# A change to a kernel

A Trainium2 kernel in raw Bass. Each change is traced through the code before it is run; then its result is given, and at the end why.

## The inputs

From the reference program:

~~~python
D_MODEL = 1024
BATCH = 1
SEQ = 256
DEPTH = 1
DEC_BATCH = 1
DEC_SEQ = 64
PAST_LEN = 128
CHUNK = 64
GLA_HEADS = 4
GLA_DK = D_MODEL // 2 // GLA_HEADS
GLA_DV = D_MODEL // GLA_HEADS
GLA_RANK = 16
GLA_GATE_NORM = 16.0
GLA_NORM_EPS = 1e-5
RWKV_HEAD = 64
RWKV_DIM = D_MODEL
RWKV_HEADS = RWKV_DIM // RWKV_HEAD
RWKV_W_RANK = 64
RWKV_A_RANK = 64
RWKV_G_RANK = 128
RWKV_GN_EPS = 64e-5
SSM_INNER = 2 * D_MODEL
SSM_HEADDIM = 64
SSM_HEADS = SSM_INNER // SSM_HEADDIM
SSM_GROUPS = 4
SSM_STATE = 128
SSM_CONV = 4
SSM_CONV_DIM = SSM_INNER + 2 * SSM_GROUPS * SSM_STATE
SSM_NORM_EPS = 1e-5
N_EXPERTS = 64
TOP_K = 8
N_EXPERT_GROUPS = 8
TOPK_GROUPS = 4
D_EXPERT = D_MODEL // 4
D_SHARED = D_EXPERT
ROUTED_SCALE = 2.5
MOE_BLOCK = 256
DN_ALPHA = (2.0 * DEPTH) ** 0.25
DN_BETA = (8.0 * DEPTH) ** -0.25
LN_EPS = 1e-5
N_GATE = 3 * D_MODEL
GLA_PROJ = 2 * GLA_HEADS * GLA_DK + 2 * GLA_HEADS * GLA_DV + GLA_RANK
SSM_PROJ = SSM_INNER + SSM_CONV_DIM + SSM_HEADS
~~~

The reference program's inputs, by name, type and shape:

~~~text
x_prompt: float32 [1, 256, 1024]
x_sample: float32 [1, 64, 1024]
state_gla: float32 [1, 1, 4, 128, 256]
state_rwkv: float32 [1, 1, 16, 64, 64]
state_rwkv_shift: float32 [1, 1, 1, 3328]
state_ssm: float32 [1, 1, 32, 64, 128]
state_ssm_conv: float32 [1, 1, 3, 3072]
ln_in_g: float32 [1024]
ln_in_b: float32 [1024]
w_in: float32 [1, 1024, 14640]
gla_wa2: float32 [1, 16, 512]
gla_ba: float32 [1, 512]
gla_norm_g: float32 [1, 256]
gla_wo: float32 [1, 1024, 1024]
rwkv_mu: float32 [1, 3328]
rwkv_w0: float32 [1, 1024]
rwkv_w2: float32 [1, 64, 1024]
rwkv_a0: float32 [1, 1024]
rwkv_a2: float32 [1, 64, 1024]
rwkv_g2: float32 [1, 128, 1024]
rwkv_k_k: float32 [1, 1024]
rwkv_k_a: float32 [1, 1024]
rwkv_r_k: float32 [1, 16, 64]
rwkv_ln_g: float32 [1, 1024]
rwkv_ln_b: float32 [1, 1024]
rwkv_wo: float32 [1, 1024, 1024]
ssm_conv_w: float32 [1, 4, 3072]
ssm_conv_b: float32 [1, 3072]
ssm_dt_bias: float32 [1, 32]
ssm_a_log: float32 [1, 32]
ssm_d: float32 [1, 32]
ssm_norm_g: float32 [1, 2048]
ssm_wo: float32 [1, 2048, 1024]
w_out: float32 [1, 1024, 1024]
ln1_g: float32 [1, 1024]
ln1_b: float32 [1, 1024]
w_router: float32 [1, 1024, 64]
router_bias: float32 [1, 64]
exp_w1: float32 [1, 64, 1024, 256]
exp_w3: float32 [1, 64, 1024, 256]
exp_w2: float32 [1, 64, 256, 1024]
sh_w1: float32 [1, 1024, 256]
sh_w3: float32 [1, 1024, 256]
sh_w2: float32 [1, 256, 1024]
ln2_g: float32 [1, 1024]
ln2_b: float32 [1, 1024]
~~~

## The kernel

This version passes the check below. Parts that the changes do not touch are left out, as marked.

~~~python
import concourse.bass as bass
from concourse import mybir
from contextlib import ExitStack
FP32 = mybir.dt.float32
I32 = mybir.dt.int32
ALU = mybir.AluOpType
ACT = mybir.ActivationFunctionType
AX = mybir.AxisListType
D = 1024
KT = D // 128
NTOK = 320
TT3 = 3
# ... lines 13 to 36 left out
V_BA, V_GNG, V_CW, V_CB, V_SNG, V_DSK, V_DTB, V_ALOG, V_TOK8 = 82, 86, 88, 184, 208, 224, 240, 241, 242
NV = 245
C_ID, C_ONE, C_BLK, C_M2, C_ML, C_E, C_RST, C_LH, C_PM, C_SEL, C_TRI, C_IOTA = (
    0, 128, 256, 384, 512, 576, 640, 1152, 1280, 1296, 1328, 1456)
NC = 1456 + NTOK
DECAY = 0.6065306597126334
GLA_SCALE = 128 ** -0.5
ALPHA = 2.0 ** 0.25
NE, TOPK, NG, DE = 64, 8, 8, 256
CAP = 64
# ... lines 47 to 54 left out
def hybrid_layer(nc, io):
    ctx = ExitStack()
    with ctx:
        sems = {}
        def sem(name):
            if name not in sems:
                sems[name] = ctx.enter_context(nc.semaphore(name))
            return sems[name]
        ut = nc.dram_tensor("projected", (NT, 128, NCH, CW), FP32, kind="Internal").ap()
        slots = nc.dram_tensor("expert_rows", (SLOTS, D), FP32, kind="Internal").ap()
        PS = ctx.enter_context(nc.psum_tensor("PS", [128, 8, 512], FP32))
        def sb(name, *shape):
            return ctx.enter_context(nc.sbuf_tensor(name, [128, *shape], FP32))
        CON = sb("constants", NC)
        VEC = sb("feature_vectors", NV)
        HISTS = sb("history", NT, 2, HIST)
        H0 = sb("h0", TT3, D)
        H0T = sb("h0T", KT, NTOK)
        REGION = sb("region", 53100 - (NC + NV + NT * 6 + TT3 * D + KT * NTOK))
        ID, ONE, BLK = (CON[:, c:c + 128] for c in (C_ID, C_ONE, C_BLK))
        M2, ML, E = CON[:, C_M2:C_M2 + 128], CON[:, C_ML:C_ML + 64], CON[:, C_E:C_E + 64]
        LH, PM, SEL, TRI = (CON[:, a:a + n] for a, n in ((C_LH, 128), (C_PM, 16), (C_SEL, 32), (C_TRI, 128)))
# ... lines 77 to 82 left out
        def take(*shape):
            n = size(shape)
            v = REGION[:, at[0]:at[0] + n]
            at[0] += n
            return shaped(v, *shape)
        def shaped(v, *shape):
            names = "abcd"[:len(shape)]
            if len(shape) <= 1:
                return v
            return v.rearrange(f"p ({' '.join(names)}) -> p {' '.join(names)}",
                               **{k: s for k, s in zip(names[1:], shape[1:])})
        def vec(a, n, w):
            return VEC[:, a:a + n].unsqueeze(2).to_broadcast([128, n, w])
        def over(ap, n, m, w):
            return ap.unsqueeze(1).to_broadcast([128, n, w])
        def head(ap, h):
            return ap[64 * h:64 * h + 64]
        def half(ap, h):
            return ap[64 * h:64 * h + 64, :, 64 * h:64 * h + 64]
        def bank(b, *shape, n=512):
            return shaped(PS[:, b, 0:n], *shape)
        def split(b, o=0):
            return lambda j: shaped(PS[:, b + j // 4, o:o + 256], 4, L)[:, j % 4]
# ... lines 106 to 109 left out
        def banks(b, k, *shape):
            v = PS[:, b:b + k, :].rearrange("p b n -> p (b n)")
            return shaped(v, *shape)
        WR = take(RING, KT, 128)
        STG = take(RING, NCH, CW)
        OT = take(32, NTOK)
        mixer_base = at[0]
        USS = take(2, 26, L)
        LOW, GS = take(L), take(L)
        (WS, AS, CS, GP, G, GI, KK, SQ, K2, KA, TA, BQ, BV, YS) = (take(8, L) for _ in range(14))
        AR = take(8, 2, L)
        BIN, KIN, BTOK, KTOK, TT = (take(8, L) for _ in range(5))
        VS, XS, SAS, SS = (take(8, L) for _ in range(4))
        PSK, PSI = take(2, 8, L), take(2, 8, L)
        SB, SK = take(8, 2, L), take(8, 2, L)
        PTT = take(8, 2, L)
        SHO, GLAST, GSL = take(2, 26), take(8), take(L)
        GATE, BVL, RN, ZERO = take(8, L), take(8, L), take(8, L), take(D)
        CV, CVO = take(RING, NCH, L), take(2, 24, HIST)
# ... lines 129 to 131 left out
        XC, UM, UZ = take(24, L), take(L), take(16, L)
        XS_, XD = take(16, L), take(16, L)
        XDT, XET = take(16, L), take(16, L)
        BT2, CT, BTM, CBM = take(4, 2, L), take(4, L), take(4, 128), take(4, L)
        T1, AB, LB, DT, AC, SELL = take(L), take(L), take(L), take(L), take(L), take(32)
        DAL, NA = take(80), take(1)
        DTS, ACS, ALS, EL = DAL[:, 0:16], DAL[:, 16:32], DAL[:, 32:48], DAL[:, 48:80]
        RD, SEG, EBC, YO, YC, SN = take(16, L), take(16, L), take(16, L), take(16, L), take(16, L), take(2048)
        RG = take(4, L)
# ... lines 141 to 143 left out
        UG, UA, WA2 = take(24, L), take(L), take(512)
        T4, AB4, LB4, CS4, EG, EI, EE, QD, KI, KE, RG4 = (take(4, L) for _ in range(11))
        VT, KET, SCT, SG, O8, SQO, RR = take(4, 128), take(2, 128), take(2, L), take(4, 256), take(8, L), take(8, L), take(8, L)
        mixer_end = max(at[0], 24576)
        at[0] = mixer_base
        GT = take(24, NCH, L)
        GTF = GT.rearrange("p t c w -> p t (c w)")
        slot = [[REGION[:, (2 * r + i) * 6144:(2 * r + i) * 6144 + 6144] for i in range(2)] for r in range(3)]
        W13 = [[v[:, 0:4096] for v in pair] for pair in slot]
        W2 = [[v[:, 4096:6144] for v in pair] for pair in slot]
        ROWS = [shaped(REGION[:, (24576 if k < 3 else 0) + k % 3 * 4096:][:, 0:4096], 4, D) for k in range(6)]
        assert mixer_base + 24 * NTOK <= mixer_end
        at[0] = mixer_end
        MG, MTMP, WOUT = take(8, NTOK), take(2, NTOK), take(KT, D)
        assert at[0] <= 36864
        at[0] = 36864
        OH, XE, Y, ACC = take(2, 3, 128), take(KT, 128), take(2, D), take(3, D)
        PLACE, INFO, SIL, GA = take(3, NE), take(3, 2 * NE), take(256), take(2)
        TKI, BN2, MV2, RS2, NM2 = take(2), take(3, 2, 6), take(3, 2), take(3), take(3)
        CNT, FLAGW = take(1), take(1)
        BN1, MV1, RS1 = BN2, MV2, RS2
        assert at[0] <= REGION.shape[1], at[0]
# ... lines 166 to 175 stand in the diff
        IDX = ctx.enter_context(nc.sbuf_tensor("row_index", [128, 2], I32))
        FLAG = ctx.enter_context(nc.sbuf_tensor("overflow", [128, 1], I32))
        SKIP = 4096
        def fold_rows(e, rw):
            e.tensor_tensor(rw[:, 0:2], rw[:, 0:2], rw[:, 2:4], ALU.add)
            e.drain()
            e.tensor_tensor(rw[:, 0], rw[:, 0], rw[:, 1], ALU.add)
            return e.drain()
        def sum_rows(e, k, cols):
            t, w = k // 2, 128 if k < 4 else 64
            rw = ROWS[k][0:w, :, cols]
            fold_rows(e, rw)
            e.tensor_tensor(ACC[0:w, t, cols], ACC[0:w, t, cols], rw[:, 0], ALU.add)
# ... lines 189 to 196 left out
        LNB = shaped(REGION[:, mixer_base:mixer_base + 2 * D], 2, D)
        BN = shaped(REGION[:, mixer_base + 2 * D:mixer_base + 2 * D + 36], 3, 2, 6)
        MV = shaped(REGION[:, mixer_base + 2 * D + 36:mixer_base + 2 * D + 42], 3, 2)
        RS = REGION[:, mixer_base + 2 * D + 42:mixer_base + 2 * D + 45]
        GBR = REGION[0:16, mixer_base + 2 * D + 48:mixer_base + 2 * D + 176]
        GB = REGION[:, mixer_base + 2 * D + 176:mixer_base + 2 * D + 192]
        EVICTED = 2 * TT3 - 1
# ... lines 204 to 209 left out
        def _(sp):
            x = io['x'].rearrange("t p d -> p t d")
            sp.dma_start(H0[:, 0, :], x[:, 0, :]).then_inc(sem("x_first"), 16)
            sp.dma_start(ID, io['consts'][:, C_ID:C_ID + 128]).then_inc(sem("ident_in"), 16)
            sp.dma_start(GBR, io['lnv'][0:2, :].rearrange("r (k f) -> (r k) f", f=128)).then_inc(sem("ident_in"), 16)
            sp.dma_start(H0[:, 1:, :], x[:, 1:, :]).then_inc(sem("x_rest"), 16)
# ... lines 216 to 222 left out
            sp.dma_start(CON[:, 128:], io['consts'][:, 128:]).then_inc(sem("consts_in"), 16)
            sp.dma_start(VEC[:, :], io['vecs']).then_inc(sem("vectors_in"), 16)
            sp.dma_start(HISTS[:, :, :, :], io['hist']).then_inc(sem("vectors_in"), 16)
            for k in range(2):
                sp.dma_start(LNB[:, k, :], io['lnv'][k:k + 1, :].to_broadcast([128, D])).then_inc(sem("ln_in"), 16)
# ... lines 228 to 340 left out
            for k in range(2):
                sp.dma_start(LN1[:, k, :], io['lnv'][2 + k:3 + k, :].to_broadcast([128, D])).then_inc(sem("ln_in"), 16)
# ... lines 343 to 361 left out
            sp.dma_start(WOUT, io['w_out']).then_inc(sem("w_out_in"), 16)
# ... lines 363 to 369 left out
            sp.dma_start(WRT, io['w_router']).then_inc(sem("router_in"), 16)
            sp.dma_start(RB, io['router_bias'].to_broadcast([128, NE])).then_inc(sem("router_in"), 16)
            sp.wait_ge(sem("merged"), 8)
            sp.dma_start(slot[1][1], io['moe_w'][NE, :, :]).then_inc(sem("shared_in"), 16)
            def up_weights(e, r, i):
                sp.dma_start(W13[r][i], io['moe_w'][e, :, 0:4096]).then_inc(sem(f"weights_in{r}"), 16)
            def down_weights(e, r, i):
                sp.dma_start(W2[r][i], io['moe_w'][e, :, 4096:6144]).then_inc(sem(DOWN_IN[r]), 16)
            for e in (0, 1, 2, 4, 5, 3):
                if e == 4:
                    sp.wait_ge(sem("w_out_done"), TT3)
# ... lines 381 to 384 left out
            for k in range(2):
                sp.dma_start(LN2[:, k, :], io['lnv'][4 + k:5 + k, :].to_broadcast([128, D])).then_inc(sem("ln_in"), 16)
# ... lines 387 to 405 left out
            for h in range(2):
                sp.dma_start(head(ROWS[4], h), rows[:, 4 * h:4 * h + 4, :]).then_inc(sem("halves_in"), 16)
# ... lines 408 to 421 left out
            for t in range(TT3):
# ... lines 423 to 427 left out
                sp.dma_start(io['out_y'][t, 0:w], ACC[0:w, t, :]).then_inc(sem("y_out"), 16)
            sp.wait_ge(sem("y_out"), 16 * TT3)
        @block.tensor
        def _(pe):
# ... lines 432 to 441 left out
            for t in range(TT3):
                w = 128 if t < 2 else 64
                pe.wait_ge(sem("h_ready"), t + 1)
                for k in range(KT):
                    last = turned(bank(2 * t + k // 4, 4, 128)[:, k % 4], H0[:, t, k * 128:k * 128 + 128], ID)
                last.then_inc(sem("h_turned"), 1)
            pe.wait_ge(sem("h0T_ready"), EVICTED)
# ... lines 449 to 578 left out
            def ssm(c):
# ... lines 580 to 622 left out
                w = banks(0, 4, 2, 16, L)
                for g in range(4):
                    for h in range(2):
                        last = mm(w[:, h, 4 * g:4 * g + 4], head(BTM, h)[:, g], head(XET, h)[:, 4 * g:4 * g + 4], **full)
# ... lines 627 to 641 left out
            def gla(c):
# ... lines 643 to 648 left out
                for j in range(4):
                    for q in range(2):
                        o = j * 128 + 64 * q
                        last = mm(head(bank(0, 4, L, n=256)[:, j], q), WA2[:, o:o + 64], UA, **full)
                last.then_inc(sem("gl_pre"), 1)
                for a in range(4):
                    for g in range(2):
                        last = mm(head(bank(1, 4, 128)[:, a], g), UG[:, 8 + 4 * g + a], ID, **full)
# ... lines 657 to 664 left out
                for a in range(2):
                    for g in range(2):
                        last = mm(head(bank(0, 2, L, n=128)[:, a], g), KI[:, 2 * g + a], QD[:, 2 * g + a], **full)
                for a in range(2):
                    for g in range(2):
                        last = mm(head(bank(3, 2, 128, n=256)[:, a], g), KE[:, 2 * g + a], ID, **full)
# ... lines 671 to 673 left out
                for j in range(8):
                    for q in range(2):
                        o = (j % 2) * 128 + 64 * q
                        mm(head(bank(4 + j // 4, 4, L, n=256)[:, j % 4], q), SG[:, j // 2, o:o + 64], QD[:, j // 2],
# ... lines 678 to 680 left out
                for a in range(4):
                    for x in range(2):
                        for g in range(2):
                            q = x ^ g
                            last = mm(head(bank(4 + g, 4, L, n=256)[:, a], q), head(VT[:, a], g)[:, 64 * q:64 * q + 64],
                                      head(SCT[:, a // 2], g), start=False, stop=True, skip_group_check=True)
                last.then_inc(sem("mixed"), 1)
                w = banks(1, 2, 4, 256)
                for a in range(2):
                    for g in range(2):
                        last = mm(w[:, 2 * g + a], head(KET[:, a], g), head(VT[:, 2 * a:2 * a + 2], g), **full)
# ... lines 692 to 703 left out
            def merge_part(d, q, b):
                pe.wait_ge(sem(f"weights_in{q}"), d * 16 + 16 * ((NT + RING - 1 - q) // RING + 1))
                for k in range(KT):
                    last = mm(PS[:, b, 0:NTOK], WR[:, q, k, :], OT[:, 8 * q + k, :],
                              start=(k == 0 and q < 3), stop=(k == KT - 1 and q != 2))
# ... lines 709 to 713 left out
            def merge_step(d, p):
                pe.wait_ge(sem("merged"), d)
                for q in STEP_ORDER:
                    merge_part(d + (q != 1), q, (MERGE_BANKS[p] if q == 1 else MERGE_BANKS[1 - p])[q])
            merge_part(0, 1, 1)
            merge_part(1, 3, 4)
            for q in STEP_ORDER:
                merge_part(1 + (q != 1), q, MERGE_BANKS[q == 1][q])
            with pe.Fori(1, 3) as d2:
                for p in range(2):
# ... lines 724 to 763 stand in the diff
                for u in range(t + 1):
                    last = mm(PS[:, 3, t * NE:t * NE + NE], TRI if u == t else ONE, CHO[:, u, :], start=(u == 0), stop=(u == t))
            for u in range(TT3):
                last = mm(PS[:, 3, 192:192 + NE], ONE, CHO[:, u, :], start=(u == 0), stop=(u == TT3 - 1))
            last.then_inc(sem("places"), 1)
# ... lines 769 to 783 stand in the diff
                if h == 0:
                    pe.wait_ge(sem("onehot"), n + 1)
                    pe.wait_ge(sem("x_left"), n + 1)
                for k in range(4):
                    for t in range(2):
                        last = mm(bank(h, 4, 128)[:, k], H0[:, t, (4 * h + k) * 128:(4 * h + k) * 128 + 128], OH[:, p, t, :],
                                  start=(h == 0 and k == 0 and t == 0), stop=(h == 1), skip_group_check=True)
                if h == 0:
                    for k in range(4):
                        for g in range(2):
                            last = mm(bank(g, 4, 128)[:, k], head(H0, g)[:, 2, (4 * g + k) * 128:(4 * g + k) * 128 + 128],
                                      head(OH, g)[:, p, 2, :], start=(g == 1 and k == 0), stop=(g == 0), skip_group_check=True)
                    last.then_inc(sem("x_half"), 1)
                else:
                    if more:
                        for t in range(TT3):
                            last = mm(PS[:, 4, 0:4], OH[:, p, t, :], INFO[:, t, bass.ds(m * 4, 4)], start=(t == 0), stop=(t == TT3 - 1))
                    else:
                        for i in range(2):
                            for t in range(TT3):
                                last = mm(PS[tiles(i), 4, 0:2], OH[:, p, t, tiles(i)], INFO[:, t, 4 * m + 2 * i:4 * m + 2 * i + 2],
                                          start=(t == 0), stop=(t == TT3 - 1))
                    if not sent:
                        for i in range(2):
                            for t in range(TT3):
                                w = 128 if t < 2 else 64
                                last = mm(PS[tiles(i), 4, 2:3], OH[0:w, p, t, tiles(i)], VEC[0:w, V_TOK8 + t:V_TOK8 + t + 1],
                                          start=(t == 0), stop=(t == TT3 - 1))
                    last.then_inc(sem("x_done"), 1)
            def hidden(n, r, loads):
# ... lines 814 to 816 left out
                for k in range(KT):
                    for i in range(2):
                        last = mm(PS[tiles(i), 2, :], XE[:, k, tiles(i)], W13[r][i][:, k * 512:k * 512 + 512],
                                  start=(k == 0), stop=(k == KT - 1))
# ... lines 821 to 835 left out
                                      W2[r][i][:, f * D + h * 512:f * D + h * 512 + 512], start=(f == 0), stop=(f == 1))
                last.then_inc(sem("pair_done"), 1)
            back = ((0, 1), (4, 7), (2, 3))
            def combine(t, p, first=False, last=False):
                w = 128 if t < 2 else 64
                for h in range(2):
# ... lines 842 to 849 stand in the diff
                turn(n)
                gather(n + 1, n + 1, (n + 1) % 2, 1, n + 1 < SENT)
                down(n, n % 3, n // 3 + 1)
            n = NP - 1
            hidden(n, n % 3, n // 3 + 1)
            pe.wait_ge(sem("turned_back"), 2)
# ... lines 856 to 873 left out
            with pe.If(more > 0):
                pe.wait_ge(sem("added"), TT3)
                with pe.Fori(0, NP) as m:
                    for b in range(NBLK - 1):
                        n = m * (NBLK - 1) + (NP + b)
                        for h in range(2):
                            gather(n, m, b % 2, h, True, True)
# ... lines 881 to 884 left out
        def _(act):
            def a_(out, in_, f, **kw):
                return nc.scalar.activation(out, in_, f, **kw)
            def root(x, asked, n, done):
                act.wait_ge(sem(asked), n)
                a_(x, x, ACT.Sqrt)
                act.drain().then_inc(sem(done), 1)
            for t in range(TT3):
                root(RS[:, t:t + 1], "ln_var", t + 1, "ln_rstd")
            for t in range(TT3):
                w = 128 if t < 2 else 64
                act.wait_ge(sem("h_turned"), t + 1)
                for k in range(KT if t == 0 else KT // 2):
                    a_(H0T[:, k, t * 128:t * 128 + w], banks(2 * t, 2, KT, 128)[:, k, 0:w], ACT.Identity,
                       scale=GB[:, k:k + 1], bias=GB[:, KT + k:KT + k + 1])
                act.drain().then_inc(sem("h0T_ready"), 1)
            act.wait_ge(sem("vectors_in"), 32)
            for i in range(RING):
                nc.scalar.sem_inc(sem(f"store_done{i}"), 16)
            nc.scalar.sem_inc(sem("tile_moved"), 2)
            def move(m, i):
# ... lines 906 to 909 left out
                src = bank(6 + i % 2, NCH, L, n=NTOK)
# ... lines 911 to 913 left out
                if mixed:
# ... lines 915 to 918 left out
                    a_(CV[:, i], src, ACT.Identity, scale=VEC[:, V_CW + 72 + k:V_CW + 73 + k], bias=VEC[:, V_CB + k:V_CB + k + 1])
# ... lines 920 to 993 left out
            for n in range(PRE, N_RW):
# ... lines 995 to 999 left out
                if n == PRE + 2:
                    root(RN, "rw_ssc", 1, "rw_rn")
# ... lines 1002 to 1006 left out
            root(TA, "rw_varc", NCH, "rw_rstd")
# ... lines 1008 to 1010 left out
            a_(NA, VEC[:, V_ALOG:V_ALOG + 1], ACT.Exp)
            act.drain().then_inc(sem("gates_ready"), 1)
            nc.scalar.sem_inc(sem("ss_bcs"), 1)
# ... lines 1014 to 1019 left out
            def ssm(c):
# ... lines 1021 to 1035 left out
                a_(EBC, banks(3, 2, 16, L), ACT.Exp)
# ... lines 1037 to 1049 left out
                root(RG, "variance", one, "rstd")
# ... lines 1051 to 1060 left out
            def gla(c):
# ... lines 1062 to 1085 left out
                root(RG4, "variance", NCH + one, "rstd")
                fill(3)
            for c in range(NPC):
                gla(c)
            gla(NPC)
            meet(act, 4)
            with act.Fori(0, 4) as d2:
                for p in range(2):
                    act.wait_ge(sem(f"gates_in{p}"), d2 * 48 + 48)
                    g = GTF.rearrange("p (g d) w -> p g d w", g=3)[:, :, d2 * 2 + p, :]
# ... lines 1096 to 1117 stand in the diff
            nc.scalar.sem_inc(sem("x_left"), 1)
            def x_step(n):
                act.wait_ge(sem("x_half"), n + 1)
                a_(XE[:, 0:4], bank(0, 4, 128), ACT.Copy)
                act.drain().then_inc(sem("x_left"), 1)
            def silu_step(n):
                act.wait_ge(sem("hid_done"), n + 1)
# ... lines 1125 to 1151 left out
            for t in range(TT3):
                w = 128 if t < 2 else 64
                act.wait_ge(sem("ln_var"), 2 * TT3 + t + 1)
# ... lines 1155 to 1158 left out
                a_(ACC[0:w, t, :], ACC[0:w, t, :], ACT.Identity, scale=RS2[0:w, t:t + 1], bias=NM2[0:w, t:t + 1])
                act.drain().then_inc(sem("ln_rstd"), 1)
        @block.vector
        def _(dve):
            def tt(out, a, b, op):
                return dve.tensor_tensor(out, a, b, op)
            def ts(out, a, s1, s2, op0, op1=None):
                return dve.tensor_scalar(out, a, s1, s2, op0, op1) if op1 is not None else \
                    dve.tensor_scalar(out, a, s1, s2, op0)
            def stt(out, a, s, b, op0, op1):
                return dve.scalar_tensor_tensor(out=out, in0=a, scalar=s, in1=b, op0=op0, op1=op1)
            mul, add, sub, mx = ALU.mult, ALU.add, ALU.subtract, ALU.max
            def layer_norm(X, t, g, b, n_ln, BN=BN, MV=MV, RS=RS, w=128, eps=1e-5):
                X, BN, MV, RS, g, b = X[0:w], BN[0:w], MV[0:w], RS[0:w], g[0:w], b[0:w]
                for k in range(2):
                    dve.bn_stats(BN[:, t, k, :], X[:, t, k * 512:k * 512 + 512])
                dve.drain()
                dve.bn_aggr(MV[:, t, :], BN[:, t, :, :].rearrange("p a b -> p (a b)"))
                dve.drain()
                ts(RS[:, t:t + 1], MV[:, t, 1:2], eps, None, add)
                dve.drain()
                dve.reciprocal(RS[:, t:t + 1], RS[:, t:t + 1])
                dve.drain().then_inc(sem("ln_var"), 1)
                dve.wait_ge(sem("ln_rstd"), n_ln)
                ts(X[:, t, :], X[:, t, :], MV[:, t, 0:1], RS[:, t:t + 1], sub, mul)
                dve.drain()
                tt(X[:, t, :], X[:, t, :], g, mul)
                dve.drain()
                tt(X[:, t, :], X[:, t, :], b, add)
                return dve.drain()
# ... lines 1189 to 1191 left out
            def spread(t):
                w = 128 if t < 2 else 64
                for k in range(2):
                    dve.bn_stats(BN[0:w, t, k, :], H0[0:w, t, k * 512:k * 512 + 512])
# ... lines 1196 to 1198 left out
                ts(RS[0:w, t:t + 1], MV[0:w, t, 1:2], 1e-5, None, add)
                dve.drain()
                dve.reciprocal(RS[0:w, t:t + 1], RS[0:w, t:t + 1])
                dve.drain().then_inc(sem("ln_var"), 1)
            def centred(t):
                w = 128 if t < 2 else 64
                dve.wait_ge(sem("ln_rstd"), t + 1)
                ts(H0[0:w, t, :], H0[0:w, t, :], MV[0:w, t, 0:1], RS[0:w, t:t + 1], sub, mul)
                dve.drain().then_inc(sem("h_ready"), 1)
# ... lines 1208 to 1219 left out
            for t in range(1, TT3):
                w = 128 if t < 2 else 64
                dve.wait_ge(sem("h_turned"), t + 1)
# ... lines 1223 to 1225 left out
                dve.drain().then_inc(sem("h0T_ready"), 1)
# ... lines 1227 to 1238 left out
            nc.vector.sem_inc(sem("rw_state"), 1)
# ... lines 1240 to 1242 left out
            def convolve(n):
# ... lines 1244 to 1253 left out
                nc.vector.sem_inc(sem(f"store_done{i}"), 16)
# ... lines 1255 to 1396 left out
            nc.vector.sem_inc(sem("ss_z_free"), 1)
# ... lines 1398 to 1421 left out
            def ssm(c):
# ... lines 1423 to 1450 left out
                tt(YC, banks(0, 2, 16, L), YO, add)
# ... lines 1452 to 1458 left out
                nc.vector.sem_inc(sem("ss_z_free"), 1)
# ... lines 1460 to 1462 left out
                tt(sn, sn, EL.unsqueeze(2).to_broadcast([128, 32, 64]), mul)
# ... lines 1464 to 1466 left out
                tt(sn, sn, banks(0, 4, 2, 16, L), add)
                dve.drain().then_inc(sem("ss_state"), 1)
                dve.wait_ge(sem("square_sums"), one)
                ts(RG, bank(5, 4, L, n=256), 1.0 / 512, 1e-5, mul, add)
                dve.drain()
                dve.reciprocal(RG, RG)
# ... lines 1473 to 1482 left out
            nc.vector.sem_inc(sem("rows_free"), 1)
            nc.vector.sem_inc(sem("gl_out"), 1)
            def gla(c):
# ... lines 1486 to 1489 left out
                stt(AB4, T4, -1.0, T4, mul, mx)
                dve.drain().then_inc(sem("softplus_in"), 1)
                dve.wait_ge(sem("softplus_out"), NCH + one)
                stt(T4, T4, 0.0, LB4, ALU.min, sub)
                dve.drain()
                flat = lambda x: x.rearrange("p a b -> p (a b)")
                dve.tensor_tensor_scan(flat(CS4), CON[:, C_RST:C_RST + 4 * L], flat(T4), 0.0, mul, add)
                dve.drain()
                tt(EE, CS4[:, :, L - 1:L].to_broadcast([128, 4, L]), CS4, sub)
                dve.drain().then_inc(sem("gl_cs"), 1)
                dve.wait_ge(sem("decays"), NCH + one)
                stt(QD, UG[:, 0:4], GLA_SCALE, EG, mul, mul)
# ... lines 1502 to 1508 left out
                nc.vector.sem_inc(sem("rows_free"), 1)
# ... lines 1510 to 1516 left out
                tt(SG, SG, EG[:, :, L - 1:L].to_broadcast([128, 4, 256]), mul)
                dve.drain()
                dve.wait_ge(sem("state_sums"), NCH + one)
                tt(SG, SG, banks(1, 2, 4, 256), add)
                dve.drain().then_inc(sem("gl_state"), 1)
                dve.wait_ge(sem("square_sums"), NCH + one)
                ts(RG4, SUMS4[c], 1.0 / 256, 1e-5, mul, add)
                dve.drain()
                dve.reciprocal(RG4, RG4)
# ... lines 1526 to 1531 left out
                for i in range(2):
                    ts(o4[:, :, i], o4[:, :, i], VEC[:, V_GNG + i:V_GNG + i + 1], None, mul)
                dve.drain()
                tt(OT[:, 8:16, bass.ds(c * L, L)], O8, RR, mul)
# ... lines 1536 to 1541 left out
            def merge(d, of, done):
                dve.wait_ge(sem("tile_done"), done)
                dve.wait_ge(sem("gates_ready"), d + 2)
                b = [PS[:, k, 0:NTOK] for k in of]
                tt(MG[:, d, :], b[0], GTF[:, d + 8, :], mul)
                tt(MTMP[:, 0], b[1], GTF[:, d, :], mul)
                tt(MTMP[:, 1], b[2], GTF[:, d + 16, :], mul)
                dve.drain()
                tt(MG[:, d, :], MG[:, d, :], MTMP[:, 0], add)
# ... lines 1551 to 1556 stand in the diff
                    merge(d2 * 2 + (p + 1), MERGE_BANKS[1 - p], d2 * 8 + (4 * p + NT + 10))
# ... lines 1558 to 1672 stand in the diff
                dve.tensor_copy(XE[:, 4:8], bank(1, 4, 128))
                if more:
                    for i in range(2):
                        q = slice(64 * i, 64 * i + 64)
                        dve.tensor_copy(GA[q, p:p + 1], PS[q, 4, 2 * i:2 * i + 1])
                        ts(IDX[q, p:p + 1], PS[q, 4, 2 * i + 1:2 * i + 2], float(SKIP), None, add)
                    dve.drain().then_inc(sem("x_right"), 1)
                    return
                dve.tensor_copy(GA[:, p:p + 1], PS[:, 4, 0:1])
                if sent:
                    ts(IDX[:, p:p + 1], PS[:, 4, 1:2], float(SKIP), None, add)
                else:
                    ts(TKI[:, p:p + 1], PS[:, 4, 2:3], 0.125, None, mul)
                dve.drain().then_inc(sem("x_right"), 1)
            def hid_step(n):
                dve.wait_ge(sem("silu_ready"), n + 1)
                tt(HID, SIL, PS[:, 2, 256:512], mul)
                dve.drain().then_inc(sem("hid_ready"), 1)
            def y_step(n, p):
                dve.wait_ge(sem("pair_done"), n + 1)
                ts(Y[:, p, 0:512], PS[:, 5, :], GA[:, p:p + 1], None, mul)
                dve.drain().then_inc(sem("y_left"), 1)
# ... lines 1695 to 1701 stand in the diff
            for n in range(NP):
                hid_step(n)
                if n + 1 < NP:
                    x_step(n + 1, (n + 1) % 2, n + 1 < SENT)
                if n + 2 < NP:
                    onehot(n + 2, n % 2, 0)
                if n == NP - 2:
                    for p in range(2):
                        ts(OH[:, p].rearrange("p a b -> p (a b)")[:, 0:NTOK], CON[:, C_IOTA:C_IOTA + NTOK], TKI[:, p:p + 1],
                           None, ALU.is_equal)
# ... lines 1712 to 1721 left out
            for t in range(TT3):
# ... lines 1723 to 1726 left out
                acc = ACC[0:w, t, :].rearrange("p (a b) -> p a b", b=512)
                tt(acc, acc, b, add)
                dve.drain().then_inc(sem("added"), 1)
            with dve.If(more > 0):
                dve.memset(ROWS[0][:, 0, :], 0.0)
                dve.drain().then_inc(sem("cleared"), 1)
                with dve.Fori(0, NP) as m:
                    for b in range(NBLK - 1):
                        n = m * (NBLK - 1) + (NP + b)
                        onehot(m, b % 2, b + 1)
# ... lines 1737 to 1739 left out
                for k in range(6):
                    dve.wait_ge(sem(f"rows_in{k}"), 32 if k < 4 else 16)
                    sum_rows(dve, k, slice(0, D))
            dve.wait_ge(sem("ln_in"), 96)
            def normed(t, w):
                dve.wait_ge(sem("ln_rstd"), 2 * TT3 + t + 1)
                x = ACC[0:w, t, :]
# ... lines 1747 to 1751 left out
            for t in range(TT3):
                w = 128 if t < 2 else 64
                for k in range(2):
                    dve.bn_stats(BN2[0:w, t, k, :], ACC[0:w, t, k * 512:k * 512 + 512])
# ... lines 1756 to 1758 left out
                ts(RS2[0:w, t:t + 1], MV2[0:w, t, 1:2], 1e-5, None, add)
                ts(NM2[0:w, t:t + 1], MV2[0:w, t, 0:1], -1.0, None, mul)
                dve.drain()
                dve.reciprocal(RS2[0:w, t:t + 1], RS2[0:w, t:t + 1])
                dve.drain().then_inc(sem("ln_var"), 1)
# ... lines 1764 to 1767 left out
        def _(pool):
            ptt, mul, add, sub = pool.tensor_tensor, ALU.mult, ALU.add, ALU.subtract
            pool.wait_ge(sem("h0T_ready"), EVICTED)
            pool.wait_ge(sem("ln_in"), 32)
            for k, op in ((0, mul), (1, add)):
                for t in range(TT3):
                    w = 128 if t < 2 else 64
                    ptt(H0[0:w, t, :], H0[0:w, t, :], LNB[0:w, k, :], op)
                pool.drain()
            nc.gpsimd.sem_inc(sem("h_kept"), 1)
            meet(pool, 1)
            nc.gpsimd.sem_inc(sem("rows_free"), 1)
# ... lines 1780 to 1785 left out
            def late_out(c):
# ... lines 1787 to 1796 left out
                ptt(OT[:, 0:8, bass.ds(c * L, L)], YS, GATE, mul)
# ... lines 1798 to 1833 left out
            def scatter(m, p, n):
                pool.wait_ge(sem("y_left"), n + 2)
                pool.wait_ge(sem("y_right"), n + 2)
                nc.gpsimd.sem_inc(sem("rows_taken"), 1)
# ... lines 1838 to 1841 left out
                nc.gpsimd.sem_inc(sem("rows_out"), 1)
# ... lines 1843 to 1846 left out
            for k in range(4):
                pool.wait_ge(sem(f"rows_in{k}"), 16)
                sum_rows(pool, k, slice(SHARE[k], D)).then_inc(sem("rows_summed"), 1)
            pool.wait_ge(sem("halves_in"), 32)
            fold_rows(pool, ROWS[4][:, :, SHARE[4]:D]).then_inc(sem("rows_summed"), 1)
            with pool.If(more > 0):
                pool.wait_ge(sem("tokens"), TT3)
                nc.gpsimd.sem_inc(sem("rows_out"), 2)
# ... lines 1855 to 1941 left out
    a['w_out'] = np.ascontiguousarray(_tiles(g['w_out'], D)[0])
# ... lines 1943 to 1987 left out
~~~

## The check

Each version is built for the chip and then run in the instruction-level simulator with its race detector on. The run must end, and the outputs must be finite and agree with the reference within bounds. A version can fail by a data race, a semaphore race, a deadlock, NaN or inf, wrong values, a read of memory that it has not written, or a refusal by the build. The simulator fills memory that was never written with NaN and refuses most reads of bytes that still belong to an earlier tile.

## Change 1, to the kernel above

~~~diff
--- before.py
+++ after.py
@@ -166,10 +166,11 @@
         LN1 = Y
         at[0] = 36864
         WRT, RB, SCO, CHO, TIE3 = take(KT, NE), take(NE), take(3, NE), take(3, NE), take(3, NE)
-        SBI, TIE, TIE2, TRK, GTE, CTOT = (take(NE) for _ in range(6))
-        TOP, GSC, GM = take(NG, 8), take(8), take(8)
+        SBI, CTOT = take(3, NE), take(NE)
+        TOP, GSC, GM, CNT3 = take(3, NG, 8), take(3, 8), take(3, 8), take(3)
         assert at[0] <= 36864 + 768 + 1024
         HF = HISTS.rearrange("p a b c -> p (a b c)")
+        TRK = shaped(HF[:, 0:192], 3, NE)
         HID, HIDT = HF[:, 0:256], shaped(HF[:, 256:512], 2, 128)
         HT = H0T.rearrange("p a b -> p (a b)")
         SHID, LN2 = shaped(HT[:, 0:2 * NTOK], 2, NTOK), shaped(HT[:, 0:2 * D], 2, D)
@@ -724,40 +725,58 @@
                     merge_step(d2 * 2 + p, p)
             merge_step(6, 0)
             merge_part(7, 1, MERGE_BANKS[1][1])
-            pe.wait_ge(sem("merged"), 8)
+            pe.wait_ge(sem("merged"), 7)
             pe.wait_ge(sem("w_out_in"), 16)
+            for k in range(KT):
+                if k == KT - 1:
+                    pe.wait_ge(sem("merged"), 8)
+                for h in range(2):
+                    last = mm(head(PS, h)[:, 6 + h, :], MG[:, k, 256:NTOK], WOUT[:, k, h * 512:h * 512 + 512],
+                              start=(k == 0), stop=(k == KT - 1))
+            last.then_inc(sem("w_out_done"), 1)
             pe.wait_ge(sem("router_in"), 32)
-            def w_out(t):
-                w = 128 if t < 2 else 64
-                for h in range(2):
-                    for k in range(KT):
-                        last = mm(PS[0:w, 2 * t + h, :], MG[:, k, t * 128:t * 128 + w], WOUT[:, k, h * 512:h * 512 + 512],
-                                  start=(k == 0), stop=(k == KT - 1))
-                last.then_inc(sem("w_out_done"), 1)
-            def route(t):
-                w = 128 if t < 2 else 64
-                pe.wait_ge(sem("h_ready"), TT3 + t + 1)
+            def w_out(t, h):
+                for k in range(KT):
+                    last = mm(PS[:, 2 * t + h, :], MG[:, k, t * 128:t * 128 + 128], WOUT[:, k, h * 512:h * 512 + 512],
+                              start=(k == 0), stop=(k == KT - 1))
+                return last
+            def turn_rows(t):
+                pe.wait_ge(sem("h_ready"), 2 * TT3 - t)
                 for k in range(KT):
                     last = turned(bank(2 * t + k // 4, 4, 128)[:, k % 4], H0[:, t, k * 128:k * 128 + 128], ID)
                 last.then_inc(sem("h_turned"), 1)
-                pe.wait_ge(sem("h0T_ready"), EVICTED + t + 1)
+            def logits(t):
+                pe.wait_ge(sem("h0T_ready"), EVICTED + TT3 - t)
                 for k in range(KT):
-                    last = mm(PS[0:w, 2 * t, 0:NE], H0T[:, k, t * 128:t * 128 + w], WRT[:, k, :], start=(k == 0), stop=(k == KT - 1))
+                    for q in range(2 if t < 2 else 1):
+                        o = t * 128 + 64 * q
+                        last = mm(head(PS, q)[:, 2 * t, 0:NE], H0T[:, k, o:o + 64], WRT[:, k, :], start=(k == 0), stop=(k == KT - 1))
                 last.then_inc(sem("logits"), 1)
-            w_out(0)
-            w_out(1)
-            route(0)
-            w_out(2)
-            route(1)
-            route(2)
+            w13 = shaped(W13[1][1], KT, 512)
+            def shared_hidden(f, cols):
+                for k in range(KT):
+                    last = mm(PS[:, 4 + f, cols], w13[:, k, f * 128:f * 128 + 128], H0T[:, k, cols],
+                              start=(k == 0), stop=(k == KT - 1))
+                return last
+            w_out(1, 0)
+            w_out(1, 1).then_inc(sem("w_out_done"), 1)
+            turn_rows(2)
+            w_out(0, 0)
+            turn_rows(1)
+            logits(2)
+            w_out(0, 1).then_inc(sem("w_out_done"), 1)
+            logits(1)
             pe.wait_ge(sem("shared_in"), 16)
-            w13 = shaped(W13[1][1], KT, 512)
+            later = slice(128, NTOK)
+            shared_hidden(2, later)
+            shared_hidden(3, later)
+            pe.wait_ge(sem("scores"), 1)
+            shared_hidden(0, later)
+            turn_rows(0)
+            shared_hidden(1, later)
+            logits(0)
             for f in (2, 3, 0, 1):
-                if f == 0:
-                    pe.wait_ge(sem("scores"), TT3)
-                for k in range(KT):
-                    last = mm(PS[:, 4 + f, 0:NTOK], w13[:, k, f * 128:f * 128 + 128], H0T[:, k, :],
-                              start=(k == 0), stop=(k == KT - 1))
+                last = shared_hidden(f, slice(0, 128))
             last.then_inc(sem("shared_hid"), 1)
             pe.wait_ge(sem("chosen"), 1)
             for t in range(TT3):
@@ -769,15 +788,14 @@
             pe.wait_ge(sem("shared_act"), 1)
             w2 = shaped(W2[1][1], 2, D)
             for t in range(TT3):
-                w = 128 if t < 2 else 64
                 pe.wait_ge(sem("shared_free"), t + 1)
-                for h in range(2):
-                    for f in range(2):
-                        last = mm(PS[0:w, 4 + 2 * (t % 2) + h, :], SHID[:, f, t * 128:t * 128 + w],
+                for f in range(2):
+                    for h in range(2):
+                        out = PS[:, 4 + 2 * t + h, :] if t < 2 else head(PS, h)[:, 4 + h, :]
+                        last = mm(out, SHID[:, f, t * 128:t * 128 + (128 if t < 2 else 64)],
                                   w2[:, f, h * 512:h * 512 + 512], start=(f == 0), stop=(f == 1))
                 last.then_inc(sem("shared_out"), 1)
             pe.drain().then_inc(sem("shared_used"), 1)
-            pe.wait_ge(sem("shared_free"), TT3 + 2)
             def tiles(i):
                 return slice(64 * i, 64 * i + 64)
             def gather(n, m, p, h, sent=True, more=False):
@@ -842,8 +860,9 @@
                     done = mm(PS[0:w, back[t][h], :], OH[:, p].rearrange("p a b -> p (a b)")[:, t * 128:t * 128 + w],
                               Y[:, p, h * 512:h * 512 + 512], start=first, stop=last)
                 return done
-            for h in range(2):
-                gather(0, 0, 0, h)
+            gather(0, 0, 0, 0)
+            pe.wait_ge(sem("shared_free"), TT3 + 2)
+            gather(0, 0, 0, 1)
             for n in range(NP - 1):
                 hidden(n, n % 3, n // 3 + 1)
                 gather(n + 1, n + 1, (n + 1) % 2, 0)
@@ -1096,22 +1115,27 @@
                     a_(g, g, ACT.Sigmoid)
                     act.drain().then_inc(sem("gates_ready"), 1)
             def h1_root(t):
-                root(RS1[:, t:t + 1], "ln_var", TT3 + t + 1, "ln_rstd")
-            def route(t):
+                root(RS1[:, t:t + 1], "ln_var", 2 * TT3 - t, "ln_rstd")
+            def h1_turned(t):
                 w = 128 if t < 2 else 64
-                act.wait_ge(sem("h_turned"), TT3 + t + 1)
+                act.wait_ge(sem("h_turned"), 2 * TT3 - t)
                 a_(H0T[:, :, t * 128:t * 128 + w], banks(2 * t, 2, KT, 128)[:, :, 0:w], ACT.Copy)
                 act.drain().then_inc(sem("h0T_ready"), 1)
-                act.wait_ge(sem("logits"), t + 1)
+            def score(t):
+                w = 128 if t < 2 else 64
+                act.wait_ge(sem("logits"), TT3 - t)
                 a_(SCO[0:w, t, :], PS[0:w, 2 * t, 0:NE], ACT.Sigmoid)
                 act.drain().then_inc(sem("scores"), 1)
+            h1_root(2)
+            h1_turned(2)
+            h1_root(1)
+            h1_turned(1)
+            act.wait_ge(sem("score_room"), 1)
+            score(2)
+            score(1)
             h1_root(0)
-            act.wait_ge(sem("score_room"), 1)
-            h1_root(1)
-            route(0)
-            h1_root(2)
-            route(1)
-            route(2)
+            h1_turned(0)
+            score(0)
             act.wait_ge(sem("shared_hid"), 1)
             a_(SHID, PS[:, 4:6, 0:NTOK], ACT.Silu)
             act.drain().then_inc(sem("shared_silu"), 1)
@@ -1551,6 +1575,7 @@
                 dve.drain()
                 tt(MG[:, d, :], MG[:, d, :], MTMP[:, 1], add)
                 dve.drain().then_inc(sem("merged"), 1)
+            dve.tensor_copy(H0[64:128, 2, 512:D], H0[0:64, 2, 512:D])
             merge(0, (6, 1, 7), NT + 6)
             with dve.Fori(0, 3) as d2:
                 for p in range(2):
@@ -1558,115 +1583,121 @@
             merge(7, MERGE_BANKS[1], NT + 32)
             dve.wait_ge(sem("ln_in"), 64)
             dve.memset(SCO, 0.0)
-            dve.memset(CHO, 0.0)
-            dve.memset(PLACE, 0.0)
             dve.drain().then_inc(sem("score_room"), 1)
             def h1(t):
-                w = 128 if t < 2 else 64
-                dve.wait_ge(sem("w_out_done"), t + 1)
-                stt(H0[0:w, t, :], H0[0:w, t, :], ALPHA, banks(2 * t, 2, D)[0:w], mul, add)
-                dve.drain()
-                layer_norm(H0, t, LN1[:, 0, :], LN1[:, 1, :], TT3 + t + 1, BN1, MV1, RS1)
+                dve.wait_ge(sem("w_out_done"), TT3 - t)
+                if t == 2:
+                    for h in range(2):
+                        stt(H0[0:64, 2, 512 * h:512 * h + 512], head(H0, h)[:, 2, 512 * h:512 * h + 512], ALPHA,
+                            head(PS, h)[:, 6 + h, :], mul, add)
+                else:
+                    stt(H0[:, t, :], H0[:, t, :], ALPHA, banks(2 * t, 2, D), mul, add)
+                dve.drain()
+                layer_norm(H0, t, LN1[:, 0, :], LN1[:, 1, :], 2 * TT3 - t, BN1, MV1, RS1, 128 if t < 2 else 64)
                 if t == 2:
                     dve.tensor_copy(H0[64:128, 2, 512:D], H0[0:64, 2, 512:D])
                     dve.drain()
                 nc.vector.sem_inc(sem("h_ready"), 1)
-            def choose(out, x, th, k, n):
-                ts(out, x, th, None, ALU.is_gt)
-                ts(TIE[:, 0:n], x, th, None, ALU.is_equal)
-                dve.drain()
-                dve.tensor_reduce(CNT, out, AX.X, add)
-                dve.tensor_tensor_scan(TRK[:, 0:n], TIE[:, 0:n], CON[:, C_ONE:C_ONE + n], 0.0, add, mul)
-                dve.drain()
-                tt(TRK[:, 0:n], TRK[:, 0:n], CNT.to_broadcast([128, n]), add)
-                dve.drain()
-                ts(TRK[:, 0:n], TRK[:, 0:n], float(k), None, ALU.is_le)
-                dve.drain()
-                tt(TIE[:, 0:n], TIE[:, 0:n], TRK[:, 0:n], mul)
-                dve.drain()
-                tt(out, out, TIE[:, 0:n], add)
-                dve.drain()
-            def route(t):
-                w = 128 if t < 2 else 64
-                dve.wait_ge(sem("scores"), t + 1)
-                tt(SBI, SCO[:, t, :], RB, add)
-                dve.drain()
+            def wide(ap, n):
+                return ap.to_broadcast([128, TT3, n])
+            def choose(out, x, th, k, tie, rank, n):
+                tt(out, x, wide(th, n), ALU.is_gt)
+                tt(tie, x, wide(th, n), ALU.is_equal)
+                dve.drain()
+                dve.tensor_reduce(CNT3, out, AX.X, add)
+                for t in range(TT3):
+                    dve.tensor_tensor_scan(rank[:, t], tie[:, t], CON[:, C_ONE:C_ONE + n], 0.0, add, mul)
+                dve.drain()
+                tt(rank, rank, wide(CNT3.unsqueeze(2), n), add)
+                dve.drain()
+                stt(tie, rank, float(k), tie, ALU.is_le, mul)
+                dve.drain()
+                tt(out, out, tie, add)
+                dve.drain()
+            for t in reversed(range(TT3)):
+                h1(t)
+            dve.wait_ge(sem("scores"), TT3)
+            tt(SBI, SCO, RB.unsqueeze(1).to_broadcast([128, TT3, NE]), add)
+            dve.drain()
+            for t in range(TT3):
                 for g in range(NG):
-                    dve.max(TOP[:, g, :], SBI[:, 8 * g:8 * g + 8])
-                dve.drain()
-                tt(GSC, TOP[:, :, 0], TOP[:, :, 1], add)
-                dve.drain()
-                dve.max(TOP[:, 0, :], GSC)
-                dve.drain()
-                choose(GM, GSC, TOP[:, 0, 3:4], 4, NG)
-                ts(GM, GM, -1.0, 1e30, add, mul)
-                dve.drain()
-                s3 = SBI.rearrange("p (g k) -> p g k", k=8)
-                tt(s3, s3, GM.unsqueeze(2).to_broadcast([128, NG, 8]), add)
-                dve.drain()
-                dve.max(TOP[:, 0, :], SBI)
-                dve.drain()
-                choose(TIE2, SBI, TOP[:, 0, 7:8], TOPK, NE)
-                dve.tensor_copy(CHO[0:w, t, :], TIE2[0:w])
-                dve.drain()
-                tt(GTE, SCO[:, t, :], CHO[:, t, :], mul)
-                dve.drain()
-                dve.tensor_reduce(CNT, GTE, AX.X, add)
-                dve.drain()
-                ts(CNT, CNT, 1e-30, None, mx)
-                dve.drain()
-                dve.reciprocal(CNT, CNT)
-                dve.drain()
-                ts(INFO[:, t, 0:2 * NE:2], GTE, CNT, 2.5, mul, mul)
-                dve.tensor_tensor_scan(TRK, CHO[:, t, :], CON[:, C_ONE:C_ONE + NE], 0.0, add, mul)
-                dve.drain()
-                ts(TRK, TRK, VEC[:, V_TOK8 + t:V_TOK8 + t + 1], -1.0 - SKIP, add, add)
-                dve.drain()
-                dve.tensor_copy(INFO[:, t, 1:2 * NE:2], TRK)
-                dve.drain()
-            h1(0)
-            h1(1)
-            route(0)
-            h1(2)
-            route(1)
-            route(2)
+                    dve.max(TOP[:, t, g, :], SBI[:, t, 8 * g:8 * g + 8])
+            dve.drain()
+            tt(GSC, TOP[:, :, :, 0], TOP[:, :, :, 1], add)
+            dve.drain()
+            for t in range(TT3):
+                dve.max(TOP[:, t, 0, :], GSC[:, t])
+            dve.drain()
+            choose(GM, GSC, TOP[:, :, 0, 3:4], 4, TIE3[:, :, 0:NG], TRK[:, :, 0:NG], NG)
+            ts(GM, GM, -1.0, 1e30, add, mul)
+            dve.drain()
+            for t in range(TT3):
+                s3 = SBI[:, t].rearrange("p (g k) -> p g k", k=8)
+                tt(s3, s3, GM[:, t].unsqueeze(2).to_broadcast([128, NG, 8]), add)
+            dve.drain()
+            for t in range(TT3):
+                dve.max(TOP[:, t, 0, :], SBI[:, t])
+            dve.drain()
+            choose(CHO, SBI, TOP[:, :, 0, 7:8], TOPK, TIE3, TRK, NE)
+            dve.memset(CHO[64:128, 2], 0.0)
+            dve.drain().then_inc(sem("chosen"), 1)
+            tt(TIE3, SCO, CHO, mul)
+            for t in range(TT3):
+                dve.tensor_tensor_scan(TRK[:, t], CHO[:, t], CON[:, C_ONE:C_ONE + NE], 0.0, add, mul)
+            dve.drain()
+            dve.tensor_reduce(CNT3, TIE3, AX.X, add)
+            stt(INFO[:, :, 1:2 * NE:2], TRK, -1.0 - SKIP, wide(VEC[:, V_TOK8:V_TOK8 + TT3].unsqueeze(2), NE), add, add)
+            dve.drain()
+            ts(CNT3, CNT3, 1e-30, None, mx)
+            dve.drain()
+            dve.reciprocal(CNT3, CNT3)
+            dve.drain()
+            stt(INFO[:, :, 0:2 * NE:2], TIE3, 2.5, wide(CNT3.unsqueeze(2), NE), mul, mul)
+            dve.drain()
             dve.memset(INFO[64:128, 2], 0.0)
-            dve.drain().then_inc(sem("chosen"), 1)
+            dve.drain()
             dve.wait_ge(sem("shared_silu"), 1)
             tt(SHID, SHID, PS[:, 6:8, 0:NTOK], mul)
             dve.drain().then_inc(sem("shared_act"), 1)
             nc.vector.sem_inc(sem("shared_free"), 2)
+            ts(TIE3[:, 0:2], CHO[:, 0:2], -1e4, 1e4, mul, add)
+            for g in range(2):
+                ts(head(TIE3, g)[:, 2], CHO[0:64, 2], -1e4, 1e4, mul, add)
             dve.wait_ge(sem("places"), 1)
             ts(PLACE[:, 0:2], bank(3, 8, NE)[:, 0:2], 1.0, None, mul)
             for g in range(2):
                 ts(head(PLACE, g)[:, 2], PS[0:64, 3, 128:192], 1.0, None, mul)
             dve.tensor_copy(CTOT, PS[:, 3, 192:192 + NE])
-            ts(TIE3[:, 0:2], CHO[:, 0:2], -1e4, 1e4, mul, add)
-            for g in range(2):
-                ts(head(TIE3, g)[:, 2], CHO[0:64, 2], -1e4, 1e4, mul, add)
             dve.drain()
             tt(PLACE, PLACE, TIE3, add)
+            dve.drain()
+            def onehot(m, p, b):
+                for t in range(TT3):
+                    for i in range(2):
+                        ts(OH[:, p, t, 64 * i:64 * i + 64], CON[:, C_IOTA + CAP * b:C_IOTA + CAP * b + CAP],
+                           PLACE[:, t, bass.ds(m * 2 + i, 1)], None, ALU.is_equal)
+                dve.drain().then_inc(sem("onehot"), 1)
             dve.tensor_reduce(CNT, CTOT, AX.X, mx)
             dve.drain()
             ts(CNT, CNT, float(CAP), None, ALU.is_gt)
             dve.drain()
             dve.tensor_copy(FLAG[:, :], CNT)
             dve.drain().then_inc(sem("flag"), 1)
-            for t in range(TT3):
-                w = 128 if t < 2 else 64
+            onehot(0, 0, 0)
+            for t in range(2):
                 dve.wait_ge(sem("shared_out"), t + 1)
-                stt(ACC[0:w, t, :], H0[0:w, t, :], ALPHA, banks(4 + 2 * (t % 2), 2, D)[0:w], mul, add)
+                stt(ACC[:, t, :], H0[:, t, :], ALPHA, banks(4 + 2 * t, 2, D), mul, add)
                 dve.drain()
                 nc.vector.sem_inc(sem("shared_free"), 1)
+            dve.wait_ge(sem("shared_out"), TT3)
+            for h in range(2):
+                stt(ACC[0:64, 2, 512 * h:512 * h + 512], head(H0, h)[:, 2, 512 * h:512 * h + 512], ALPHA,
+                    head(PS, h)[:, 4 + h, :], mul, add)
+            dve.drain()
+            nc.vector.sem_inc(sem("shared_free"), 1)
             nc.vector.sem_inc(sem("y_left"), 1)
             nc.vector.sem_inc(sem("y_right"), 1)
             nc.vector.sem_inc(sem("rows_out"), 2)
-            def onehot(m, p, b):
-                for t in range(TT3):
-                    for i in range(2):
-                        ts(OH[:, p, t, 64 * i:64 * i + 64], CON[:, C_IOTA + CAP * b:C_IOTA + CAP * b + CAP],
-                           PLACE[:, t, bass.ds(m * 2 + i, 1)], None, ALU.is_equal)
-                dve.drain().then_inc(sem("onehot"), 1)
             def x_step(n, p, sent=True, more=False):
                 dve.wait_ge(sem("x_done"), n + 1)
                 dve.wait_ge(sem("rows_out"), n + 1)
@@ -1695,7 +1726,6 @@
             def add_rows(k):
                 dve.wait_ge(sem(f"rows_in{k}"), 16)
                 sum_rows(dve, k, slice(0, SHARE[k]))
-            onehot(0, 0, 0)
             onehot(1, 1, 0)
             more = overflowed(dve)
             x_step(0, 0)
~~~

### Trace

1. Hunks in order.
 - Layout: SBI, TOP, GSC, GM and the new CNT3 become three-tile; TRK moves into HF[:, 0:192].
 - PE: the tail `w_out` uses banks 6 and 7 after `merged` 7; rows run 2, 1, 0; shared hidden is split by columns.
 - PE: shared output for t=2 uses bank 4 (low half) and bank 5 (high half); the `shared_free` 5 wait moves between the halves of gather 0.
 - ScalarE: new order of roots, turns and scores.
 - VectorE: early copy into H0[64:128, 2, 512:D]; SCO is still cleared, but the CHO and PLACE memsets go; h1(2) reads two halves and calls `layer_norm` with 64 rows; batched `choose`; INFO rebuilt; `onehot(0, 0, 0)` moves earlier.

2. Overlay size: 512+64+192+192+192 = 1152; SBI and CTOT bring 1408; TOP 192, GSC 24, GM 24, CNT3 3 bring 1651, below 1792. Does the early onehot overwrite live data? OH[:, 0] is words 0..383, inside WRT; its last reader is logits(0), which precedes `scores` 3, awaited by VectorE. XE[:, 0:4] is words 768..1279, over CHO, TIE3 and SBI. ScalarE writes it after `x_half` 1, which follows onehot 1 and the PE's own CHO reads, and VectorE's reads there were drained before onehot. Closed.

3. TRK shares HISTS with HID. HID is first written by VectorE in `hid_step`, after TRK's last read in the INFO `stt` and its drain. The history readers belong to the mixer phase; their lines are partly left out.

4. Tail banks: can merge(7) read bank 6 or 7 while the PE writes? The PE has `merged` 7, so merges 0..6 are finished. MERGE_BANKS is left out. The prologue fills tiles 0 (6, 1, 7) and 1, with tile 1's `merge_part(1, 3, 4)` in bank 4, and no printed wait before tile 1's q=1 part. On those lines MERGE_BANKS[1] has to avoid 6 and 7. MG[:, 0..6] are ready, and k=7 waits for `merged` 8. No fault is shown.

5. Counts. h1 waits `w_out_done` 1, 2, 3; increments come from the tail, w_out(1,1), w_out(0,1). `ln_var` and `ln_rstd` run 4, 5, 6; `h_ready` and `h_turned` 4, 5, 6; `h0T_ready` 6, 7, 8 with EVICTED = 5; `logits` 1, 2, 3. Is there a cycle? ScalarE does root 2, turn 2, root 1, turn 1, score 2, score 1, root 0. The PE does turn 2, w_out(0,0), turn 1, logits 2, w_out(0,1), logits 1. Score 1 needs logits 2 in count, which needs `h0T_ready` 7, already given. Then h1(0) gets `w_out_done` 3 and root 0. No cycle.

6. PSUM reuse. Bank 4 is turned for t=2, copied by ScalarE, then holds logits(2); shared f=0 waits `scores` 1. Banks 6 and 7 are read by h1(2) before `h_ready` 4. The second column range of each shared bank clears bits over the bank with its start flag; the Trainium skill's PSUM page says the data stay, and columns 128..319 are not accumulated again. Logits halves write different quadrants of one bank, which are separate zero regions. Shared output t=2 waits `shared_free` 3, after ACC 0 read banks 4 and 5. Gather half 0 writes banks 0 and 1, free since score(0); bank 4 comes after `shared_free` 5. Closed.

7. Batched selection. `wide(TOP[:, :, 0, 3:4], 8)` is [128, 3, 8]; CNT3 is [128, 3]; the scan runs once per tile; rank ≤ k times tie matches the old sequence. Removed memsets: CHO is written on all rows by `choose`, then its padding is cleared. PLACE and TIE3 get both halves of tile 2 from the `for g in range(2)` loops. INFO padding is cleared after its writes. Every printed dependent pair has a drain. Closed.

8. The early H0 copy reads what GpSimd wrote. Its ordering lies in `h_kept` and the meets, left out in part; h1(2)'s later reads have many drains in between. h1(2) for h=1 reads H0 and PSUM both from partition 64, one SBUF tensor and one PSUM tensor, which is legal.

9. Layer norm at t=2: who writes the whole of RS1's column 2? The new call ends `2 * TT3 - t, BN1, MV1, RS1, 128 if t < 2 else 64)`. With w = 64, `X, BN, MV, RS, g, b = X[0:w], BN[0:w], MV[0:w], RS[0:w], g[0:w], b[0:w]` cuts every statistic to rows 0..63. The `ts` and `reciprocal` therefore write RS1[0:64, 2] only. Before the change the default w=128 wrote all 128 rows.

10. The reader: `root(RS1[:, t:t+1], "ln_var", 2 * TT3 - t, "ln_rstd")` runs `a_(x, x, ACT.Sqrt)` on 128 partitions. It is the first h1 root, t=2. Does anything else write RS1[64:128, 2]? RS1 is RS2, 7790 words past 36864, above every mixer buffer. Tiles 1 and 0 write columns 1 and 0 only, and come later. The final RS2 writes are later and use 0:w. No printed memset covers it.

11. Is the first root a counterexample? `spread(2)` also writes RS[0:64, 2], and `root(RS[:, t:t+1], ...)` reads 128 rows. Three lines before `spread` are left out and may initialize RS; RS sits at mixer_base+2090, a different address from RS1. That root says nothing about RS1's bytes, though it leaves some doubt on how such a read is judged.

12. Consequence: Sqrt takes the NaN fill on partitions 64..127 and writes NaN back. Downstream uses RS1[0:64], so valid rows would stay finite; the fault is NaN on the way. The schedule does not matter. Other places closed or depend on left-out lines, so the forecast is NaN at the t=2 root, with a pass remaining possible if an unseen line fills RS1.

Verdict before the run: it produces NaN or inf (chance of passing: 42 in 100).

### Result

The version read memory that it had not written, or went out of bounds.

~~~text
RuntimeError: Attempt to read data for sbuf tensor region (id: 11) accessed memory that's partially uninitialized
~~~

## Trying a fix

Steps 9 and 10 found it: the message's sbuf tensor `region` is `REGION`, which holds `RS1`, and "partially uninitialized" fits a 128-row `root` over column 2 with only 64 rows written. Filling the padding also covers a full-column read of the alias `RS2` on left-out lines.

~~~diff
--- before.py
+++ after.py
@@ -1584,4 +1584,5 @@
             dve.wait_ge(sem("ln_in"), 64)
             dve.memset(SCO, 0.0)
+            dve.memset(RS1[64:128, 2:3], 1.0)
             dve.drain().then_inc(sem("score_room"), 1)
             def h1(t):
~~~

The new memset fills exactly the rows that the 64-row statistics omit, and a drain and the later `ln_var` increment order it before ScalarE's square root. Sqrt of 1.0 stays finite there. It changes no semaphore count and takes no new space. The remaining risk is a second fault hidden by this early stop, mainly in the left-out `MERGE_BANKS`, the ordering of the early H0 copy, or the regrouped selection. Chance of passing: 77 in 100.

The patched version passed the check.

The run confirms that filling rows 64 to 127 of `RS1` column 2 ends the refused read; the patched version was not run on a chip. It gives the read written bytes and keeps every hunk, at the price of one `memset`. On the printed lines no row that is used changes its value, so the patch only quiets the check; it mends no fault that the printed code shows on a chip. "`region` is `REGION`" is one reading, since the word may be generic. The remark on left-out `RS2` reads is a guess that no run tested. Cutting the h1 root to its valid rows is another place.

## Why change 1 failed

The rule comes from the message: a read like this one, which touches bytes never written, is refused, even where nothing uses them. Before the change the default `w=128` wrote every row ahead of the same full-height root.

By the code only the checker objects: the scale applied to X is cut to `RS[0:w]`, so on the printed lines the root's padding rows feed nothing. A chip would take a root of stale bytes there (not run).

The trace in hindsight. The forecast was right on place: steps 9 and 10 decided it, comparing the 64 written rows with the 128 the root reads. The address recounts: 6912 words through ACC, 7488 through INFO, 7790 through MV2.

Step 12 is false in "Sqrt takes the NaN fill on partitions 64..127 and writes NaN back": the message shows the read itself refused. The verdict's class, NaN or inf, was wrong for the same reason.

Step 10's "above every mixer buffer" rests partly on left-out layout lines. Step 11's doubt about how such a read is judged is settled: it is refused. What fills RS before the `spread(2)` root is not printed. The patched version shows that the removed memsets, the new order and the banks in steps 2 to 8, taken together, meet the check.

To carry over. When a change narrows the rows a helper writes, look at every reader of that buffer, on whichever engine, for an operand that still spans all 128 partitions, even if its extra rows are never used.
